# Rebalanced reduce steps, tail split and closing-row hand-off in a two-engine ReLU row-sum kernel

A Trainium2 kernel in raw Bass, reviewed for correctness before it was run.

## The reference

~~~python
import numpy as np
def setup_inputs():
    batch, seq, dim = 32, 512, 1024
    return {
        "x": np.random.randn(batch, seq, dim).astype(np.float32),
    }
def reference(x: np.ndarray) -> np.ndarray:
    relu_x = np.maximum(x, 0)
    return np.sum(relu_x, axis=-1).astype(np.float32)
import numpy as _np_drawn
_drawn = setup_inputs
def setup_inputs():
    _np_drawn.random.seed(29391719)
    return _drawn()
~~~

## The kernel before

This version passed the check below.

~~~python
import concourse.bass as bass
from concourse import mybir
P = 128
D = 1024
BIG = 16
NB = 3
REGIONS = [1, 111, 16]
CHUNKS = [[(0, 0, 1), (1, 0, 15)]] + [[(1, 16 * c + 15, 16)] for c in range(6)]
ACT_STEPS = [[16], [7, 9], [7, 9], [7, 9], [4, 5, 7], [3, 4, 5]]
DVE_STEPS = [[4, 5, 7], [7, 4, 5], [7, 4, 5], [7, 4, 5], [4, 5, 7], [3, 4, 5]]
TAIL = [8, 4, 2]
CUT = 912
HEAD = 256
def kernel_body(
    nc: bass.Bass,
    x: bass.AP,
    out: bass.AP,
):
    fp32 = mybir.dt.float32
    ALU = mybir.AluOpType
    AF = mybir.ActivationFunctionType
    X = mybir.AxisListType.X
    B, S, _ = x.shape
    J = B * S // P
    NBIG = len(CHUNKS)
    assert BIG * NBIG + sum(TAIL) + 2 == J == sum(REGIONS)
    xr = x.rearrange("b s d -> (b s) d")
    of = out.rearrange("b s -> (b s)")
    start = [sum(REGIONS[:i]) for i in range(len(REGIONS))]
    xv = [
        xr[P * s : P * (s + n), :].rearrange("(p j) d -> p j d", p=P)
        for s, n in zip(start, REGIONS)
    ]
    ov = [of[P * s : P * (s + n)].rearrange("(p j) -> p j", p=P) for s, n in zip(start, REGIONS)]
    buf = nc.alloc_sbuf_tensor("buf", [P, NB, BIG, D], fp32)
    w = D - CUT
    seam = nc.alloc_sbuf_tensor("seam", [P, 2 + w + HEAD + 2], fp32)
    res = nc.alloc_sbuf_tensor("res", [P, J], fp32)
    turned = nc.alloc_sbuf_tensor("turned", [P, 32], fp32)
    n_in = NBIG + len(TAIL) + 3
    s_in = [nc.alloc_semaphore(f"s_in{i}") for i in range(n_in)]
    s_act = nc.alloc_semaphore("s_act")
    s_dve = nc.alloc_semaphore("s_dve")
    s_fact = nc.alloc_semaphore("s_fact")
    s_fdve = nc.alloc_semaphore("s_fdve")
    s_half = nc.alloc_semaphore("s_half")
    s_seam = nc.alloc_semaphore("s_seam")
    s_last = nc.alloc_semaphore("s_last")
    s_turn = nc.alloc_semaphore("s_turn")
    s_store = nc.alloc_semaphore("s_store")
    s_out = nc.alloc_semaphore("s_out")
    sp, act, dve = nc.sync, nc.scalar, nc.vector
    NTWO = len(ACT_STEPS)
    done = [sum(map(len, DVE_STEPS[: c + 1])) for c in range(NTWO)]
    tb = NBIG % NB
    code = nc.main_func.blocks[0].instructions
    arrival = next(
        i
        for i, ins in enumerate(code)
        if ins.engine == mybir.EngineType.SP and type(ins).__name__ == "InstDrain"
    )
    for c in range(NBIG + 1):
        if c >= NB:
            sp.wait_ge(s_dve, done[c - NB])
        if c < NBIG:
            i = 0
            for g, j, n in CHUNKS[c]:
                sp.dma_start(
                    out=buf[:, c % NB, i : i + n, :], in_=xv[g][:, j : j + n, :]
                ).then_inc(s_in[c], 16)
                i += n
                if c == 0:
                    code.insert(arrival, code.pop())
                    arrival += 1
    r = 0
    tail = []
    for i, n in enumerate(TAIL):
        sp.dma_start(out=buf[:, tb, r : r + n, :], in_=xv[-1][:, r : r + n, :]).then_inc(
            s_in[NBIG + i], 16
        )
        tail.append((r, n, s_in[NBIG + i]))
        r += n
    rows = xv[-1].rearrange("p j d -> p (j d)")[:, r * D : (r + 2) * D]
    flat = buf[:, tb, r : r + 2, :].rearrange("p j d -> p (j d)")
    first, second, third = [(0, CUT), (D + D // 2, 2 * D), (D + HEAD, D + D // 2)]
    for k, (lo, hi) in enumerate((first, second, third)):
        sp.dma_start(out=flat[:, lo:hi], in_=rows[:, lo:hi]).then_inc(
            s_in[NBIG + len(TAIL) + k], 16
        )
    sp.dma_start(out=seam[:, 2 : 2 + w + HEAD], in_=rows[:, CUT : D + HEAD]).then_inc(s_seam, 16)
    sp.wait_ge(s_turn, 1)
    sp.dma_start(
        out=of[0:P].rearrange("(k q) -> k q", q=32), in_=turned[0:P:32, 0:32]
    ).then_inc(s_store, 16)
    sp.wait_ge(s_fact, 1)
    sp.wait_ge(s_fdve, 1)
    sp.wait_ge(s_in[-1], 16)
    sp.dma_start(out=ov[1][:, :], in_=res[:, start[1] : start[2]]).then_inc(s_store, 16)
    def on_act(t, acc):
        return act.activation(t, t, AF.Relu, accum_out=acc)
    def on_dve(t, acc):
        return dve.tensor_scalar(
            out=t, in0=t, scalar1=0.0, scalar2=None, op0=ALU.max, op1=ALU.add, accum_out=acc
        )
    def row(c, i):
        return buf[:, c % NB, i, :], res[:, c * BIG + i : c * BIG + i + 1]
    k = 0
    for c in range(NTWO):
        alone = BIG - sum(ACT_STEPS[c])
        act.wait_ge(s_in[c], 16 * len(CHUNKS[c]))
        r = 0
        ready = []
        for n in ACT_STEPS[c]:
            t = buf[:, c % NB, r : r + n, :]
            act.activation(t, t, AF.Relu).then_inc(s_act, 1)
            k += 1
            ready += [k] * n
            r += n
        for i in range(BIG - alone // 2, BIG):
            on_act(*row(c, i))
        if alone:
            dve.wait_ge(s_in[c], 16 * len(CHUNKS[c]))
            for i in range(BIG - alone, BIG - alone // 2):
                on_dve(*row(c, i))
        r = seen = 0
        for n in DVE_STEPS[c]:
            if ready[r + n - 1] > seen:
                seen = ready[r + n - 1]
                dve.wait_ge(s_act, seen)
            dve.tensor_reduce(
                out=res[:, c * BIG + r : c * BIG + r + n],
                in_=buf[:, c % NB, r : r + n, :],
                axis=X,
                op=ALU.add,
            ).then_inc(s_dve, 1)
            r += n
        if c == 1:
            dve.wait_ge(s_dve, done[c])
            dve.transpose(out=turned[:, :], in_=res[:, 0:32]).then_inc(s_turn, 1)
    j0 = NBIG * BIG
    for c in range(NTWO, NBIG):
        act.wait_ge(s_in[c], 16 * len(CHUNKS[c]))
        dve.wait_ge(s_in[c], 16 * len(CHUNKS[c]))
        for i in range(BIG):
            ins = (on_act if i % 2 else on_dve)(*row(c, i))
            if i >= BIG - 2:
                ins.then_inc(s_fact if i % 2 else s_fdve, 1)
    for r, n, s in tail:
        act.wait_ge(s, 16)
        dve.wait_ge(s, 16)
        for i in range(r, r + n):
            f = on_act if (i - r) % 2 else on_dve
            f(buf[:, tb, i, :], res[:, j0 + i : j0 + i + 1])
    lo, hi = first
    act.wait_ge(s_in[-3], 16)
    dve.wait_ge(s_in[-3], 16)
    on_act(flat[:, lo : CUT // 2], seam[:, 0:1]).then_inc(s_half, 1)
    on_dve(flat[:, CUT // 2 : hi], seam[:, 1:2]).then_inc(s_half, 1)
    k = 2 + w
    lo, hi = second
    act.wait_ge(s_in[-2], 16)
    on_act(flat[:, lo:hi], seam[:, k + HEAD : k + HEAD + 1]).then_inc(s_seam, 1)
    lo, hi = third
    dve.wait_ge(s_in[-1], 16)
    on_dve(flat[:, lo:hi], seam[:, k + HEAD + 1 : k + HEAD + 2]).then_inc(s_seam, 1)
    act.wait_ge(s_seam, 16 + 2)
    act.wait_ge(s_half, 2)
    on_act(seam[:, 0:k], res[:, J - 2 : J - 1]).then_inc(s_last, 1)
    dve.wait_ge(s_seam, 16 + 2)
    on_dve(seam[:, k : k + HEAD + 2], res[:, J - 1 : J]).then_inc(s_last, 1)
    sp.wait_ge(s_last, 2)
    sp.dma_start(out=ov[-1][:, :], in_=res[:, start[-1] : J]).then_inc(s_out, 16)
    sp.wait_ge(s_store, 16 * (len(REGIONS) - 1))
    sp.wait_ge(s_out, 16)
_INS = ['x']
_OUTS = [((32, 512), 'float32')]
def kernel(**inputs):
    import numpy as _np
    import concourse.bacc as _bacc
    from concourse import mybir as _mybir
    from concourse.bass_utils import run_bass_kernel_spmd as _run
    nc = _bacc.Bacc("TRN2", target_bir_lowering=False, num_devices=1)
    arrays, args = {}, []
    for name in _INS:
        a = _np.ascontiguousarray(inputs[name])
        if a.dtype.kind in "iu":
            a = a.astype(_np.int64)
        arrays[f"in_{name}_dram"] = a
        args.append(nc.dram_tensor(f"in_{name}_dram", a.shape, _mybir.dt.from_np(a.dtype), kind="ExternalInput").ap())
    for i, (shape, dtype) in enumerate(_OUTS):
        dt = _mybir.dt.from_np(_np.dtype(dtype))
        args.append(nc.dram_tensor(f"out_{i}_dram", shape, dt, kind="ExternalOutput").ap())
    kernel_body(nc, *args)
    r = _run(nc, [arrays], core_ids=[0])
    got = tuple(r.results[0][f"out_{i}_dram"] for i in range(len(_OUTS)))
    return got[0]
~~~

## The change

The kernel computes the sum of ReLU(x) over rows of 1024, streaming 128 rows per partition through three SBUF slots, with ScalarE and VectorE sharing the work. This version cuts the reduces of the first three chunks into finer steps, so that VectorE work is spread more evenly. It also shortens the tail to loads of nine and four rows, and brings in the last three rows with three DMAs instead of the last two rows with four. ScalarE takes row 13 whole, VectorE takes most of row 14, and the rest is summed from `seam` together with the partial sums.

~~~diff
--- before.py
+++ after.py
@@ -6,12 +6,13 @@
 NB = 3
 REGIONS = [1, 111, 16]
 CHUNKS = [[(0, 0, 1), (1, 0, 15)]] + [[(1, 16 * c + 15, 16)] for c in range(6)]
 ACT_STEPS = [[16], [7, 9], [7, 9], [7, 9], [4, 5, 7], [3, 4, 5]]
-DVE_STEPS = [[4, 5, 7], [7, 4, 5], [7, 4, 5], [7, 4, 5], [4, 5, 7], [3, 4, 5]]
-TAIL = [8, 4, 2]
-CUT = 912
-HEAD = 256
+DVE_STEPS = [[4, 4, 4, 4], [7, 3, 3, 3], [7, 3, 3, 3], [7, 4, 5], [4, 5, 7], [3, 4, 5]]
+TAIL = [9, 4]
+CUT = 784
+HEAD = 320
+SHARE = 176
 def kernel_body(
     nc: bass.Bass,
     x: bass.AP,
     out: bass.AP,
@@ -22,9 +23,9 @@
     X = mybir.AxisListType.X
     B, S, _ = x.shape
     J = B * S // P
     NBIG = len(CHUNKS)
-    assert BIG * NBIG + sum(TAIL) + 2 == J == sum(REGIONS)
+    assert BIG * NBIG + sum(TAIL) + 3 == J == sum(REGIONS)
     xr = x.rearrange("b s d -> (b s) d")
     of = out.rearrange("b s -> (b s)")
     start = [sum(REGIONS[:i]) for i in range(len(REGIONS))]
     xv = [
@@ -33,12 +34,12 @@
     ]
     ov = [of[P * s : P * (s + n)].rearrange("(p j) -> p j", p=P) for s, n in zip(start, REGIONS)]
     buf = nc.alloc_sbuf_tensor("buf", [P, NB, BIG, D], fp32)
     w = D - CUT
-    seam = nc.alloc_sbuf_tensor("seam", [P, 2 + w + HEAD + 2], fp32)
+    seam = nc.alloc_sbuf_tensor("seam", [P, 1 + w + HEAD + 2], fp32)
     res = nc.alloc_sbuf_tensor("res", [P, J], fp32)
     turned = nc.alloc_sbuf_tensor("turned", [P, 32], fp32)
-    n_in = NBIG + len(TAIL) + 3
+    n_in = NBIG + len(TAIL) + 2
     s_in = [nc.alloc_semaphore(f"s_in{i}") for i in range(n_in)]
     s_act = nc.alloc_semaphore("s_act")
     s_dve = nc.alloc_semaphore("s_dve")
     s_fact = nc.alloc_semaphore("s_fact")
@@ -79,16 +80,16 @@
             s_in[NBIG + i], 16
         )
         tail.append((r, n, s_in[NBIG + i]))
         r += n
-    rows = xv[-1].rearrange("p j d -> p (j d)")[:, r * D : (r + 2) * D]
-    flat = buf[:, tb, r : r + 2, :].rearrange("p j d -> p (j d)")
-    first, second, third = [(0, CUT), (D + D // 2, 2 * D), (D + HEAD, D + D // 2)]
-    for k, (lo, hi) in enumerate((first, second, third)):
+    rows = xv[-1].rearrange("p j d -> p (j d)")[:, r * D : (r + 3) * D]
+    flat = buf[:, tb, r : r + 3, :].rearrange("p j d -> p (j d)")
+    first, second = [(0, D + CUT), (2 * D + HEAD, 3 * D)]
+    for k, (lo, hi) in enumerate((first, second)):
         sp.dma_start(out=flat[:, lo:hi], in_=rows[:, lo:hi]).then_inc(
             s_in[NBIG + len(TAIL) + k], 16
         )
-    sp.dma_start(out=seam[:, 2 : 2 + w + HEAD], in_=rows[:, CUT : D + HEAD]).then_inc(s_seam, 16)
+    sp.dma_start(out=seam[:, 1 : 1 + w + HEAD], in_=rows[:, D + CUT : 2 * D + HEAD]).then_inc(s_seam, 16)
     sp.wait_ge(s_turn, 1)
     sp.dma_start(
         out=of[0:P].rearrange("(k q) -> k q", q=32), in_=turned[0:P:32, 0:32]
     ).then_inc(s_store, 16)
@@ -148,24 +149,23 @@
     for r, n, s in tail:
         act.wait_ge(s, 16)
         dve.wait_ge(s, 16)
         for i in range(r, r + n):
-            f = on_act if (i - r) % 2 else on_dve
+            f = on_act if (i - r + n) % 2 else on_dve
             f(buf[:, tb, i, :], res[:, j0 + i : j0 + i + 1])
     lo, hi = first
-    act.wait_ge(s_in[-3], 16)
-    dve.wait_ge(s_in[-3], 16)
-    on_act(flat[:, lo : CUT // 2], seam[:, 0:1]).then_inc(s_half, 1)
-    on_dve(flat[:, CUT // 2 : hi], seam[:, 1:2]).then_inc(s_half, 1)
-    k = 2 + w
+    act.wait_ge(s_in[-2], 16)
+    dve.wait_ge(s_in[-2], 16)
+    on_act(flat[:, lo:D], res[:, J - 3 : J - 2])
+    on_dve(flat[:, D:hi], seam[:, 0:1]).then_inc(s_half, 1)
+    k = 1 + w
     lo, hi = second
-    act.wait_ge(s_in[-2], 16)
-    on_act(flat[:, lo:hi], seam[:, k + HEAD : k + HEAD + 1]).then_inc(s_seam, 1)
-    lo, hi = third
+    act.wait_ge(s_in[-1], 16)
     dve.wait_ge(s_in[-1], 16)
-    on_dve(flat[:, lo:hi], seam[:, k + HEAD + 1 : k + HEAD + 2]).then_inc(s_seam, 1)
+    on_act(flat[:, lo : lo + SHARE], seam[:, k + HEAD : k + HEAD + 1]).then_inc(s_seam, 1)
+    on_dve(flat[:, lo + SHARE : hi], seam[:, k + HEAD + 1 : k + HEAD + 2]).then_inc(s_seam, 1)
     act.wait_ge(s_seam, 16 + 2)
-    act.wait_ge(s_half, 2)
+    act.wait_ge(s_half, 1)
     on_act(seam[:, 0:k], res[:, J - 2 : J - 1]).then_inc(s_last, 1)
     dve.wait_ge(s_seam, 16 + 2)
     on_dve(seam[:, k : k + HEAD + 2], res[:, J - 1 : J]).then_inc(s_last, 1)
     sp.wait_ge(s_last, 2)
~~~

## The check

The check is the build for the chip, then a run in the instruction-level simulator with its race detector on. The run must end, and the outputs must be finite and agree with the reference within bounds. The ways it can end:

A. it passes
B. a data race: two accesses to the same memory (SBUF, PSUM or DRAM) that nothing orders, a PSUM bank conflict among them
C. a semaphore race: a wait that different increments can meet, or an increment or clear that is not ordered with a wait and can change what the wait sees
D. deadlock or hang: instructions wait on each other for ever, whether the build finds the cycle, the simulator stops, or the run times out
E. NaN or inf turns up in an output or on the way
F. wrong values: finite, but they differ from the reference by more than the check allows
G. a read of memory that was never written or still holds another tile's data, or an access out of bounds
H. the build refuses the kernel: no space, an operand or instruction that the hardware rules do not allow, or a check of the builder such as low-precision accumulation
I. the chip stops the program with an error

## The review, before the run

**Closing rows (the most heavily changed part).** With `r = 13`, `flat` and `rows` span 3072 columns.
- `first` is 0:1808 and `second` is 2368:3072. The seam load takes `rows[:, D + CUT : 2 * D + HEAD]`, which is 1808:2368. The three meet without gap or overlap.
- The seam load has 560 columns, equal to `w + HEAD` = 240 + 320, and fills `seam[:, 1:561]`. The tensor has 563 columns.
- Column 0 gets VectorE's partial of row 14 (1024:1808). Columns 561 and 562 get the two partials of row 15 (2368:2544 and 2544:3072, with `SHARE` 176).
- `k = 241`, so ScalarE reads 0:241 and VectorE reads 241:563. Every column is written before it is read, and the two in-place outputs are disjoint. Partials are non-negative, so a second ReLU leaves them unchanged.

**Order on `seam`.** `s_seam` receives 16 from the load, 1 from ScalarE and 1 from VectorE. Both engines wait for 18, the whole total, so no partial mix of increments can meet it. Column 0 passes from VectorE to ScalarE through `s_half`. It now has one increment, and the wait was lowered to `act.wait_ge(s_half, 1)`.

**Row 13 (least trust).** `on_act(flat[:, lo:D], res[:, J - 3 : J - 2])` carries no increment. The final store reads `res[:, 112:128]` after `sp.wait_ge(s_last, 2)`. ScalarE's last instruction gives one of those two counts, and ScalarE runs in order, so the earlier write is covered. The tail rows already relied on this in the version that passed: their `f(...)` calls have no increments either.

**Input semaphores.** `n_in` = 7 + 2 + 2 = 11. The tail uses indices 7 and 8, `first` uses 9 and `second` uses 10. Therefore `s_in[-2]` and `s_in[-1]` name the right loads. SP's wait on `s_in[-1]` before the middle store still names a DMA issued earlier.

**Reduce steps.**
- The sums of `DVE_STEPS` are 16, 16, 16, 16, 16, 12, which match `ACT_STEPS`. Chunk 5 leaves four rows for the accumulate forms.
- The step counts are 4, 4, 4, 3, 3, 3, so `done` = 4, 8, 12, 15, 18, 21. It is computed from the lists and follows the change.
- Chunk 0: all four reduces need `s_act` 1, and the first one waits for it.
- Chunks 1 and 2: the step of 7 ends at the first ScalarE block. The next step ends at row 9, in the second block, so it triggers the second wait. Later steps need nothing newer.

**Slot reuse.** SP waits for 4, 8, 12, 15 and 18 before chunks 3 to 6 and the tail. The tail uses slot 1 (`tb` = 7 % 3), last held by chunk 4. Chunk 4 is fully reduced by VectorE at count 18, and each reduce follows its ScalarE write through `s_act`. All tail, `first`, `second` and seam loads come after that wait in SP order.

**Transpose.** `dve.wait_ge(s_dve, done[c])` is 8 for chunk 1, after all of `res[:, 0:32]` is written. `turned` and its store are untouched.

**Tail parity.** `(i - r + n) % 2` starts the nine-row load on ScalarE (5 against 4) and the four-row load on VectorE. Each row has exactly one owner and one `res` column, 112 to 124. Row 13 takes column 125, and the last two take 126 and 127.

**Deadlock.** SP issues every load before it waits on `s_turn`, `s_fact` or `s_fdve`. Each engine issues its `s_seam` increment before waiting for 18. `s_store` reaches 32 and `s_out` reaches 16.

**Space and rules.** `buf` takes 192 KiB per partition, and the rest is under 3 KiB, within the roughly 208 KiB usable. The fp32 offsets are element-aligned. The assertion gives 112 + 13 + 3 = 128 = `J`. Accumulation is fp32 over 1024 values.

Chances: A 95%, B 2%, C 0.5%, D 0.5%, E 0.3%, F 0.7%, G 0.5%, H 0.4%, I 0.1%.
Forecast: A

## The result

The version passed the check. It also gave the right result on a Trainium2 chip.

## Which parts matter

Each of these was run through the same check:

- the change without its part at lines 90 to 90 (from `sp.dma_start(out=seam[:, 2 : 2 + w + HEAD], in_=rows[:, CUT : D + HEAD`) of the kernel before: failed with a data race ("RaceCondition: Single-core race (core 0) / WRITE(seam) without proper synchronization with prior op WRITE(seam) that updates s_seam to 16, but this WRITE only waited on s_seam >= 0. The prior op is SDMA packets on HWDGE queue of SP (qSPDynamicHW) engines 0,1,2,3,4,5,6,7,8,9,10,11,12,13,14,15 (#12 on engine 0). / Prior Instruction I-66 :  SP DMACopy out=[dt.float32@seam_set+2:[[563, 128], [1, 560]]] in=[dt.float32@in_x_dram_set+14694160:[[16384, 128], [1, 560]]] queue=qSPDynamicHW mode=Copy oob_is_err=True cce_op=AluOpType.bypass single_packet=False ant_d")

## Why

**The seam load's destination.** This is the one part the ablation decides. The passing version loads `seam[:, 1 : 1 + w + HEAD]` from `rows[:, D + CUT : 2 * D + HEAD]`. With `CUT` 784 and `HEAD` 320, `w` is 240, so 560 columns fill 1:561. Columns 0, 561 and 562 are left free for the three partials.

With the old line kept, the tool shows the DMA writing `seam_set+2` with 560 columns, which is 2:562. With `k` = 241, column `k + HEAD` is 561, and ScalarE's partial of row 15 goes there with no earlier wait on `s_seam`. By this count it is the write the message describes as having "only waited on s_seam >= 0". The printed message does not name that second instruction.

The old line has two further faults by arithmetic. It would leave column 1 unwritten, although ScalarE reads 0:241. It would also fetch `rows` 784:1344, part of rows 13 and 14, instead of 1808:2368. The race is what the tool reported, and neither fault was run alone.

**The join on `s_seam`.** The load gives 16 and each engine's partial gives 1, so the wait for `16 + 2` needs all three. VectorE reads ScalarE's column 561 and its own column 562 after that wait, and its own increment is part of the 18. The Trainium skill's "VectorE: DVE Perf Modes" says the DRAIN alone does not make a same-engine read of fresh data safe. Dropping VectorE's increment and waiting for 17 would lose that protection (not run).

**Column 0.** The partial that ScalarE sums there now comes from VectorE alone, with one increment of `s_half` (ScalarE's closing in-place ReLU later rewrites the column), and ScalarE waits with `act.wait_ge(s_half, 1)`. In code order the increment comes first and the wait later. Had the wait stayed at 2, no second increment would exist and ScalarE would wait for ever (not run).

**Row 13.** `on_act(flat[:, lo:D], res[:, J - 3 : J - 2])` has no increment. Its result is covered by ScalarE's later increment of `s_last`, because the store waits for 2 and ScalarE supplies one of them. The check accepted this.

**Input semaphores.** `n_in` = 7 + 2 + 2 = 11, so `s_in[-2]` and `s_in[-1]` are indices 9 and 10, the two that `first` and `second` increment. If `n_in` still ended in `+ 3`, `s_in[-1]` would be a semaphore with no producer, and both engines and SP would hang on it (not run).

**Finer reduces.** The step counts are 4, 4, 4, 3, 3, 3, so `done` is 4, 8, 12, 15, 18, 21. SP's slot waits and the transpose's `dve.wait_ge(s_dve, done[c])` use this list, so they moved with the change. A literal 6 at the transpose, the old value of `done[1]`, would not have waited for the completion of chunk 1's last two reduces (not run).

**Not settled.** Only the seam line was run apart from the rest. Whether `s_half` is strictly needed beside `s_seam` was not tested. No timing is shown, so nothing here says whether the new split is faster.

## On a chip

A chip run is shown and gave the right result, so this version's agreement does not rest on the simulator alone. That reported result does not prove every ordering safe under other timing. Row 13's store depends on ScalarE finishing in order, for which the Trainium skill's "PSUM — Partial Sum Buffer" calls the ScalarE and VectorE queues strict FIFO. That is a statement about queue order; it does not say separately that an earlier instruction's write has landed.

## The review in hindsight

The forecast of A was right. The step that decided it was laying out `seam` column by column: "fills `seam[:, 1:561]`", with column 0 and columns 561 and 562 kept for partials. The left-out run shows that the new load line is needed: with the old line the load ends one column later and, by the count above, collides with column 561. The check of `s_seam` as a full total of 18 closed the other half of that place.

The review gave its least trust to row 13's write without an increment. It closed that doubt with ScalarE's order and the tail rows' precedent, and the pass agrees. The place where one stale line was shown to break the kernel was the seam load. The review checked it fully but did not say that the partials are written before any wait on that load, so the exact column bounds are the only thing keeping them apart. That is a gap in emphasis and not an error.

## What to carry to other kernels

When scratch columns sit beside a DMA destination in one fp32 tensor, as in `seam`, and nothing orders their writes with that DMA, disjoint bounds are the only protection. Recompute every offset with real numbers after any constant or column count changes, since a shift of one column was reported as a data race here. When several producers add to one semaphore and nothing orders their increments, check that the wait equals the full total, including the engine's own increment if it reads back its own result.
